# A change to a kernel

A Trainium2 kernel in raw Bass. Each change is traced through the code before it is run; then its result is given, and at the end why.

## The inputs

From the reference program:

~~~python
D_MODEL = 1024
BATCH = 1
SEQ = 256
DEPTH = 2
GRID_W = 64
CTX_LEN = 256
N_MIXERS = 2
POOL_WINDOWS = (2, 4, 8, 16)
POOL_GROUP = D_MODEL // len(POOL_WINDOWS)
DN_HEADS = 8
DN_DK = D_MODEL // DN_HEADS
DN_DV = D_MODEL // DN_HEADS
DN_CONV = 5
DN_CHUNK = 64
DN_HK = DN_HEADS * DN_DK
DN_HV = DN_HEADS * DN_DV
DN_PROJ = 2 * DN_HK + 2 * DN_HV + 4 * DN_HEADS
N_GROUPS = 4
EXPERTS_PER_GROUP = 4
N_EXPERTS = N_GROUPS * EXPERTS_PER_GROUP
TOP_K = 2
D_EXPERT = D_MODEL // 4
DEEPNORM_ALPHA = (2.0 * DEPTH) ** 0.25
DEEPNORM_BETA = (8.0 * DEPTH) ** -0.25
LN_EPS = 1e-5
N_POOL_LAYERS = (DEPTH + 1) // 2
N_DN_LAYERS = DEPTH // 2
kernel_name = "hybrid_pool_deltanet_moe_prefix_dit"
~~~

The reference program's inputs, by name, type and shape:

~~~text
x: float32 [1, 256, 1024]
c: float32 [1, 1024]
ctx: float32 [1, 256, 1024]
c_ctx: float32 [1024]
w_mod: float32 [2, 1024, 6144]
b_mod: float32 [2, 6144]
ln_g: float32 [2, 2, 1024]
ln_b: float32 [2, 2, 1024]
pool_w: float32 [1, 4, 256, 256]
pool_scale: float32 [1, 1024]
dn_w_in: float32 [1, 1024, 4128]
dn_conv: float32 [1, 5, 3072]
dn_a_log: float32 [1, 2, 8]
dn_dt_bias: float32 [1, 2, 8]
dn_norm: float32 [1, 128]
dn_w_out: float32 [1, 1024, 1024]
w_router: float32 [1024, 16]
b_router: float32 [16]
w_gate: float32 [2, 16, 1024, 256]
w_up: float32 [2, 16, 1024, 256]
w_down: float32 [2, 16, 256, 1024]
~~~

## The kernel

This version passes the check below. Parts that the changes do not touch are left out, as marked.

~~~python
import math
from contextlib import ExitStack
import concourse.bass as bass
from concourse import mybir
F32 = mybir.dt.float32
I32 = mybir.dt.int32
U32 = mybir.dt.uint32
ALU = mybir.AluOpType
ACT = mybir.ActivationFunctionType
AXX = mybir.AxisListType.X
P = 128
D = 1024
KD = D // P
# ... lines 14 to 17 left out
HALF = P // 2
# ... lines 19 to 33 left out
HEADS = 8
# ... lines 35 to 43 left out
COL = P // QUAD
# ... lines 45 to 99 left out
    v.rows = v.rows_flat.rearrange("p (n k) -> p k n", k=KD)
# ... lines 101 to 149 left out
def build(nc, in_x, in_c, in_ctx, in_c_ctx, in_w_mod, in_b_mod,
# ... lines 151 to 154 left out
    with ExitStack() as ctx:
# ... lines 156 to 158 left out
        def s(name):
            if name not in sems:
                sems[name] = ctx.enter_context(nc.semaphore(name))
            return sems[name]
# ... lines 163 to 186 left out
        def sp_mod(sp, q, k0=0, k1=KD):
# ... lines 188 to 207 left out
        def pe_mod_spread(pe, q, which):
            pe.wait_ge(s("mod_summed"), q + 1)
            for j in range(QUAD):
# ... lines 211 to 213 left out
                rows = slice(j * COL, j * COL + 2)
                pe.matmul(m.ps[:, 1 + j % 2, :], v.spread[which][rows, :], m.sums[rows, q % 2, :], start=True, stop=True
                          ).then_inc(s("mod_spread"), 1)
        def dve_mod(dve, q):
            dve.wait_ge(s("mod_mm"), KD * (q + 1))
            dve.wait_ge(s(f"mod_b{q % 2}"), 16 * QUAD * (q // 2 + 1))
            dve.tensor_tensor(m.sums[:, q % 2, :], m.ps[:, 0, :], m.sums[:, q % 2, :], ALU.add).then_inc(s("mod_summed"), 1)
        def act_mod(act, q):
            for j in range(QUAD):
                n = QUAD * (q % NQ) + j
                act.wait_ge(s("mod_spread"), QUAD * q + j + 1)
                act.copy(m.mod[:, n * BANK:(n + 1) * BANK], m.ps[:, 1 + j % 2, :]).then_inc(s("mod_ready"), 1)
        def dve_norm(dve, tag, n, xt, y, y_wait, gate, mod_next, ln_wait):
# ... lines 227 to 235 left out
            dve.scalar_tensor_tensor(out=x, in0=x, scalar=ALPHA, in1=tmp, op0=ALU.mult,
                                     op1=ALU.add).then_inc(s("ln_summed"), 1)
# ... lines 238 to 252 left out
            dve.tensor_tensor(x, tmp, m.ln[:, 1, :], ALU.add).then_inc(s("ln_x"), 1)
            if mod_next is not None:
                dve_modulate(dve, tag, n, xt, n, mod_next)
        def dve_modulate(dve, tag, n, xt, ht, which):
# ... lines 257 to 260 left out
            dve.scalar_tensor_tensor(out=h, in0=mod_vec(which[1]), scalar=1.0, in1=m.x[:, xt, :],
                                     op0=ALU.add, op1=ALU.mult).then_inc(s("ln_h_scaled"), 1)
            dve.wait_ge(s("ln_h_scaled"), hc + 1)
            dve.tensor_tensor(h, h, mod_vec(which[0]), ALU.add).then_inc(s("ln_h"), 1)
# ... lines 265 to 312 left out
        def pe_router(pe, L, beside=lambda: None):
# ... lines 314 to 336 left out
            T, E = L.tiles, N_EXPERTS
# ... lines 338 to 357 left out
        def act_router(act, L):
# ... lines 359 to 365 left out
            act.copy(v.logits_T[:, 0:L.tiles * P], m.ps[0:N_EXPERTS, 4, 0:L.tiles * P]).then_inc(s("router_logits_T"), 1)
# ... lines 367 to 370 left out
        def dve_router(dve, L):
            t_ = L.tag
            T, E, G, Q = L.tiles, N_EXPERTS, N_GROUPS, PER_GROUP
            def did(ins):
                route_steps[0] += 1
                ins.then_inc(s("route_step"), 1)
# ... lines 377 to 431 left out
            dve.tensor_scalar(v.tiles_wide, v.ones[0:E, :], v.expert_tiles, None, ALU.add).then_inc(s("router_tiles"), 1)
# ... lines 433 to 476 left out
            for c in range(2):
# ... lines 478 to 481 left out
                ins = dve.tensor_reduce(v.weights[:, c, 0:T], masked, AXX, ALU.add)
# ... lines 483 to 492 left out
                else:
                    ins.then_inc(s("router_weights"), 1)
# ... lines 495 to 536 left out
        def act_moe(act, L):
            t_ = L.tag
            act.activation(m.c_silu[:, :], m.c_rows[:, :], ACT.Silu)
            def copied(u):
                act.copy(v.rows_flat, v.rows_in[u]).then_inc(s(t_ + "rows_copied"), 1)
            def tile(j, u, first=False):
# ... lines 543 to 546 left out
                act.wait_ge(s(t_ + f"rows{u}"), 16 * j + 32)
# ... lines 548 to 551 left out
                act.copy(v.y_tile[u], m.ps[:, B_DOWN, :]).then_inc(s(t_ + f"y_tile{u}"), 1)
# ... lines 553 to 577 left out
        def pool_moe(pool, L):
# ... lines 579 to 583 left out
            def rows(u, at):
                pool.indirect_dma_start(v.rows_in[u], None, h_dram, bass.IndirectOffsetOnAxis(m.row_now[:, at:at + 1], 0)
                                        ).then_inc(s(t_ + f"rows{u}"), 16)
# ... lines 587 to 615 left out
            for u in range(2):
                pool.wait_ge(s(t_ + f"rows{u}"), 16 * pairs + 32)
# ... lines 618 to 640 left out
        def dve_back(dve, L, t):
# ... lines 642 to 644 left out
            dve.scalar_tensor_tensor(out=y, in0=v.back[:, t, 1, :], scalar=v.weights[:, 1, t:t + 1], in1=y, op0=ALU.mult,
                                     op1=ALU.add).then_inc(s("y_mixed"), 1)
            dve.wait_ge(s("y_mixed"), n)
        def pe_pool(pe, beside, between, after):
            for c in range(KD):
# ... lines 650 to 654 left out
                for t in range(MT):
                    for g in range(2):
                        rows = slice(g * HALF, (g + 1) * HALF)
# ... lines 658 to 674 left out
        def act_pool(act):
            for c in range(KD):
                act.wait_ge(s("pooled"), c + 1)
                for g in range(2):
                    act.copy(m.hT[:, c, :].rearrange("p (t g n) -> p t g n", t=MT, g=2)[:, :, g, :],
# ... lines 680 to 682 left out
        TT = (CTX + SEQ) // P
        CT = CTX // P
        ORDER = ((0, 1, 2, 3), (1, 0, 3, 2))
        DIRS = (0, 1)
        SYS = 2 * TT
        BLK = 32
        NB = P // BLK
        NV = 2 * HEADS
        W_TAB = TT * NV
        a = m.arena
        at = [0]
        def take(n, shape=None, **kw):
            r = a[:, at[0]:at[0] + n]
            at[0] += n
            return r.rearrange(shape, **kw) if shape else r
        taps = take(128)
        w_ab = take(256, "p (k n) -> p k n", k=KD)
        gc, eg, gc_signed, lnb, bdec_b, g_last, total, to_end = [take(W_TAB) for _ in range(8)]
        gates, soft = take(2 * W_TAB), take(2 * W_TAB)
        col = take(HEADS * SYS, "p (h s) -> p h s", h=HEADS)
        tab = take(HEADS * 3 * TT, "p (h k t) -> p h k t", h=HEADS, k=3)
        beta_b = take(HEADS * TT, "p (h t) -> p h t", h=HEADS)
        dt_b, a_neg = take(16), take(16)
        pad = [take(2 * 260, "p (s n) -> p s n", s=2), take(2 * 260, "p (s n) -> p s n", s=2),
               take(260, "p (s n) -> p s n", s=1)]
        kT = [take(512) for _ in range(2)]
        exp_q = take(512, "p (d n) -> p d n", d=2)
        qT_dec = [take(256) for _ in range(2)]
        N = [take(1024, "p (s n) -> p s n", s=SYS) for _ in range(2)]
# ... lines 712 to 717 stand in the diff
        rest = [take(128) for _ in range(2)]
        v_new = [take(128) for _ in range(2)]
        v_dec = rest
        z_silu = [take(256, "p (t n) -> p t n", t=XT) for _ in range(3)]
        o_rows = take(256, "p (t n) -> p t n", t=XT)
        squares_k, squares_q, squares_o = take(512), take(256), take(256)
        M = take(1024, "p (j n) -> p j n", j=BLK)
        U = take(256, "p (q n) -> p q n", q=8)
        U_part = take(256, "p (q n) -> p q n", q=8)
        norm_g = take(1)
        ss_k, ss_q, ss_o = take(4), take(2), take(2)
        length, over = take(8), take(8)
        ss_eps, over_k2 = take(4), [take(4) for _ in range(2)]
        of_head = [take(20) for _ in range(2)]
        assert at[0] <= 15360, at[0]
        free = m.h.rearrange("p t n -> p (t n)")
        v_rows = [[free[:, (2 * b + d) * 512:(2 * b + d + 1) * 512].rearrange("p (t n) -> p t n", t=TT) for d in DIRS]
# ... lines 735 to 738 left out
        conv_rows = P6.rearrange("p s n -> p (s n)")[0:CONV_ROWS, 0:P]
        abT = exp_q.rearrange("p d n -> p (d n)")[0:2 * NV, :]
# ... lines 741 to 748 stand in the diff
        def vec(x, t, d, h):
            c = t * NV + d * HEADS + h
            return x[:, c:c + 1]
        A_DECAY, A_COUNT, A_ADD, A_VALUE = 0, 4, 8, 12
        def lengths_at(h, k):
            return 6 * h + k if h < HEADS else 6 * HEADS + (h - HEADS) + 1
        def n_exp_at(h, k):
            return k if h == 0 else 6 * h - 4 + k
        def q_exp_at(x, k):
            return 6 * x + (4 if x + 1 < HEADS else 2) + k
        def keys_at(h, k):
            return k if h == 0 else 3 * h - 1 + k
        def queries_at(x):
            return keys_at(x + 1, 3) if x + 1 < HEADS else keys_at(x, 4)
        def roots_at(x):
            return sum(made(y) + closed(y) + (1 + XT) * leaves(y) for y in range(-1, x + 1))
# ... lines 765 to 769 left out
        RP = marks([(k, st, d) for st in range(TT) for k in ("kS", "v", "S") for d in DIRS
                    if not (k == "kS" and st == 0) and not (k == "S" and st == TT - 1)])
        RD = marks([(k, st, d) for st in range(TT) for k, ds in (("r", DIRS), ("vd", (0,)), ("vn", (0,)), ("S", DIRS))
# ... lines 773 to 780 left out
        def bank_sys(n, at, width):
            return m.ps[:, n, at:at + SYS * width].rearrange("p (s n) -> p s n", s=SYS)
        def act_dn_small(act):
# ... lines 784 to 786 left out
            act.dma_start(dt_b, in_dn_dt_bias[0].rearrange("d h -> (d h)").partition_broadcast(P)).then_inc(s("dn_small"), 16)
            act.dma_start(a_neg, in_dn_a_log[0].rearrange("d h -> (d h)").partition_broadcast(P)).then_inc(s("dn_small"), 16)
            act.dma_start(norm_g, in_dn_norm[0].rearrange("(p a) -> p a", a=1)).then_inc(s("dn_small"), 16)
        def sp_head(sp, h):
# ... lines 791 to 824 stand in the diff
            def then(ins):
                n[0] += 1
                ins.then_inc(s("block_step"), 1)
                pool.wait_ge(s("block_step"), n[0])
            pool.wait_ge(s("m_in"), 80 * (h + 1))
            then(pool.tensor_tensor(U, U, v.strict_rows, ALU.mult))
            for j in range(1, BLK - 1):
                q = (j - 1) // 4 + 1
                part = U_part[:, 0:q, 0:BLK - 1 - j]
                then(pool.tensor_tensor(part, U[:, 0:q, j:j + 1].to_broadcast([P, q, BLK - 1 - j]),
                                        M[:, j, j + 1:BLK].unsqueeze(1).to_broadcast([P, q, BLK - 1 - j]), ALU.mult))
                then(pool.tensor_tensor(U[:, 0:q, j + 1:BLK], U[:, 0:q, j + 1:BLK], part, ALU.subtract))
            pool.tensor_tensor(U, v.eye_rows, U, ALU.subtract).then_inc(s("block_step"), 1)
        def proj_made(h, j):
            return 4 * h + (1, 2, 4, 3)[j]
        def pe_project(pe, h, j, k0=0, k1=KD):
            if k0 == 0:
                pe.wait_ge(s(f"head_w{h % 2}"), 64 * (h // 2 + 1))
                if h >= 1 and j == 0:
                    pe.wait_ge(s("pad"), 3 * h)
# ... lines 845 to 851 stand in the diff
                               start=(k == 0), stop=(k == KD - 1))
            if k1 == KD:
                mm.then_inc(s("proj"), 1)
# ... lines 855 to 861 left out
        def act_pad(act, h, j):
            act.wait_ge(s("proj"), proj_made(h, j))
            if h >= 1:
                act.wait_ge(s("conv_step"), 3 * TAPS * (h - 1) + TAPS * (j + 1))
            n = 2 if j < 2 else 1
            act.copy(pad[j][:, :, 2:2 + SEQ], bank(6 + j % 2)[:, 0:n * SEQ].rearrange("p (s n) -> p s n", s=n)
                     ).then_inc(s("pad"), 1)
        def conv_out(h, j):
            return (kT[h % 2], vT, qT[h % 2])[j]
        def dve_conv(dve, h, j, c0=0, c1=TAPS):
            n = 2 if j < 2 else 1
            if c0 == 0:
# ... lines 874 to 876 left out
                if j != 1 and h >= 2:
                    dve.wait_ge(s("o_done"), h - 1)
            out = conv_out(h, j).rearrange("p (s n) -> p s n", s=n)
            chunk = (HEADS, 2 * HEADS, 0)[j]
            for c in range(c0, c1):
                tap = taps[:, h + c * 3 * HEADS + chunk:h + c * 3 * HEADS + chunk + 1]
                src = pad[j][:, :, c:c + SEQ]
                if c == 0:
                    ins = dve.tensor_scalar(out, src, tap, None, ALU.mult)
                else:
                    dve.wait_ge(s("conv_step"), 3 * TAPS * h + TAPS * j + c)
                    ins = dve.scalar_tensor_tensor(out=out, in0=src, scalar=tap, in1=out, op0=ALU.mult, op1=ALU.add)
                ins.then_inc(s("conv_step"), 1)
# ... lines 890 to 922 left out
            mm.then_inc(s("v_turned"), 1)
        def act_squares_k(act, h):
# ... lines 925 to 931 stand in the diff
            if h >= 2:
                act.wait_ge(s("o_done"), h - 1)
            act.copy(k_rows[h % 2], bank4(6)).then_inc(s("k_length"), 1)
# ... lines 935 to 945 left out
                               ).then_inc(s("root"), 1)
        def act_roots(act, x):
# ... lines 948 to 954 stand in the diff
                act.activation(length[:, 4:6], ss_q, ACT.Sqrt, bias=P * L2_EPS, scale=float(P)).then_inc(s("root"), 1)
# ... lines 956 to 970 stand in the diff
                act.wait_ge(s("n_args"), SYS * h + TT * (d + 1))
                act.activation(part, part, ACT.Exp).then_inc(s("exps"), 1)
# ... lines 973 to 978 left out
        def dve_roots(dve, x):
            lo = 0 if made(x) else 4 if closed(x) else 6
            hi = 8 if leaves(x) else 6 if closed(x) else 4
# ... lines 982 to 986 left out
            if made(x):
                h = x + 1
                if h >= 2:
                    dve.wait_ge(s("v_rows"), 2 * TT * (h - 1))
                value = of_head[h % 2][:, A_VALUE:A_VALUE + 2 * TT]
# ... lines 992 to 998 stand in the diff
            dve.wait_ge(s("lengths"), lengths_at(h, 2))
            dve.wait_ge(s("keys_mm"), keys_at(h, 2))
            for d in DIRS:
                dve.wait_ge(s("exps"), n_exp_at(h, d + 1))
                for t in range(TT):
                    tile = N[h % 2][:, d * TT + t, :]
# ... lines 1005 to 1010 stand in the diff
                dve.wait_ge(s("o_done"), h)
            for d in DIRS:
                for t in range(XT):
                    dve.tensor_scalar(QK[d][:, t, :], along[h % 2][:, d, CT + t, :], vec(gc, CT + t, d, h), 0.0,
                                      (ALU.subtract, ALU.add)[d], (ALU.min, ALU.max)[d]).then_inc(s("q_ready"), 1)
        def act_exp_q(act, h):
            for d in DIRS:
                act.wait_ge(s("q_ready"), 10 * h + 2 * (d + 1))
                act.activation(QK[d], QK[d], ACT.Exp, scale=(1.0, -1.0)[d]).then_inc(s("exps"), 1)
            for d in DIRS:
                act.activation(exp_q[:, d, :].rearrange("p (t n) -> p t n", t=XT), along[h % 2][:, d, CT:TT, :], ACT.Exp,
                               scale=(1.0, -1.0)[d]).then_inc(s("exps"), 1)
        def dve_query_decays(dve, h):
            for d in DIRS:
                dve.wait_ge(s("exps"), q_exp_at(h, d + 1))
                seen = (v.upper_in, v.lower_in)[d]
                dve.tensor_tensor(QK[d], QK[d], seen.unsqueeze(1).to_broadcast([P, XT, P]), ALU.min).then_inc(s("q_ready"), 1)
            dve.wait_ge(s("exps"), q_exp_at(h, 4))
            for d in DIRS:
                dve.scalar_tensor_tensor(out=qT_dec[d], in0=qT[h % 2], scalar=-1.0, in1=exp_q[:, d, :], op0=ALU.mult,
                                         op1=ALU.mult).then_inc(s("q_ready"), 1)
        def dve_queries(dve, h):
            dve.wait_ge(s("keys_mm"), queries_at(h))
            for d in DIRS:
# ... lines 1035 to 1037 left out
        def act_values(act, h, t):
            if t == 0:
                act.wait_ge(s("v_turned"), h + 1)
                act.wait_ge(s("lengths"), lengths_at(h, 6))
                if h >= 2:
                    act.wait_ge(s("rec_done"), len(RD) * (h - 1))
                    act.wait_ge(s("o_done"), h - 1)
# ... lines 1045 to 1052 left out
                           ).then_inc(s("z_silu"), 1)
        def quarter(k):
# ... lines 1055 to 1070 stand in the diff
            for u in range(SYS):
                for k in range(2):
                    one, two = quarter(2 * k), quarter(2 * k + 1)
                    mm = pe.matmul(m.ps[two, k, u * BLK:(u + 1) * BLK], N[h % 2][one, u, two], V[one, u, one],
                                   start=True, stop=True)
            mm.then_inc(s("join_mm"), 1)
        def minus_p5(eng, h, k):
            eng.wait_ge(s("join_mm"), 6 * h + 1)
# ... lines 1079 to 1086 stand in the diff
                    if u < TT or k == 1:
                        mm = pe.matmul(m.ps[one, 2 + k, u * BLK:(u + 1) * BLK], P5[two, u, :], W[two, u, two],
                                       start=True, stop=True)
                    if u >= TT or k == 0:
# ... lines 1091 to 1096 stand in the diff
            act.copy(W[quarter(0), 0:TT, quarter(1)], bank_sys(2, 0, BLK)[quarter(0), 0:TT]).then_inc(s("joined"), 1)
        def dve_closed32(dve, h):
            dve.wait_ge(s("join_mm"), 6 * h + 2)
# ... lines 1100 to 1106 stand in the diff
                    u = d * TT + t
                    mm = pe.matmul(m.ps[two, d, t * HALF:(t + 1) * HALF], N[h % 2][one, u, two], V[one, u, one],
# ... lines 1109 to 1113 left out
            return (P6[two, d * TT:(d + 1) * TT, :],
                    m.ps[two, d, 0:TT * HALF].rearrange("p (t n) -> p t n", t=TT))
# ... lines 1116 to 1122 stand in the diff
                        mm = pe.matmul(m.ps[one, 2, t * HALF:(t + 1) * HALF], P6[two, u, :], W[two, u, two], start=True, stop=True)
                    else:
                        mm = pe.matmul(m.ps[two, 3, t * HALF:(t + 1) * HALF], W[two, u, two], P6[two, u, :], start=True, stop=True)
                mm.then_inc(s("join_mm"), 1)
        def closed64(eng, h, d):
            eng.wait_ge(s("join_mm"), 6 * h + 5 + d)
            one, two = HALVES
            rows = (one, two)[d]
            out = W[one, 0:TT, two] if d == 0 else V[two, TT:SYS, one]
            return out, m.ps[rows, 2 + d, 0:TT * HALF].rearrange("p (t n) -> p t n", t=TT)
        def pe_recur(pe, h, fill):
            rd = lambda key: pe.wait_ge(s("rec_done"), len(RD) * h + RD[key])
# ... lines 1135 to 1143 stand in the diff
                    tile = slice(t * P, (t + 1) * P)
                    if st >= 1:
# ... lines 1146 to 1150 left out
                for d in DIRS:
                    t = ORDER[d][st]
                    if st >= CT:
                        if st == CT:
# ... lines 1155 to 1161 stand in the diff
                    t = ORDER[d][st]
                    if st >= 1:
                        rd(("r", st, d))
                    pe.matmul(bank(2 * d + 1)[:, 0:P], (W, V)[d][:, d * TT + t, :], rest[d] if st else v_rows[b][d][:, t, :],
                              start=True, stop=True).then_inc(s("rec_mm"), 1)
                fill()
                for d in DIRS:
# ... lines 1169 to 1173 left out
                for d in DIRS:
# ... lines 1175 to 1181 left out
            mm.then_inc(s("o_done"), 1)
        def dve_recur(dve, h, fill):
            rp = lambda key: dve.wait_ge(s("rec_mm"), len(RP) * h + RP[key])
            own = lambda key: dve.wait_ge(s("rec_done"), len(RD) * h + RD[key])
            done = lambda ins: ins.then_inc(s("rec_done"), 1)
            b = h % 2
            dve.wait_ge(s("lengths"), lengths_at(h, 6))
            for st in range(TT):
                for d in DIRS:
                    t = ORDER[d][st]
                    if st >= 1:
                        rp(("kS", st, d))
                        done(dve.scalar_tensor_tensor(out=rest[d], in0=bank(2 * d)[:, 0:P],
                                                      scalar=vec(eg, t, 0, h) if d == 0 else scalar(h, A_DECAY, t),
                                                      in1=v_rows[b][d][:, t, :], op0=ALU.mult, op1=ALU.add))
# ... lines 1197 to 1202 left out
                for d in DIRS:
# ... lines 1204 to 1213 left out
        def act_recur(act, h, fill):
            for st in range(TT):
# ... lines 1216 to 1219 left out
                if st >= CT:
                    act.copy(v_new[1], bank(3)[:, 0:P]).then_inc(s("rec_act"), 1)
                fill(st)
        def act_output_rows(act, h):
            act.wait_ge(s("o_done"), h + 1)
# ... lines 1225 to 1235 left out
        def pe_output(pe, h):
            pe.wait_ge(s("o_gated"), XT * (h + 1))
            pe.wait_ge(s("z_silu"), min(h + 3, HEADS))
# ... lines 1239 to 1244 left out
        def made(x):
            return x + 1 < HEADS
        def closed(x):
            return 0 <= x < HEADS
        def leaves(x):
            return 1 <= x <= HEADS
# ... lines 1251 to 1259 stand in the diff
                sp_blocks_in(sp, x + 1)
                sp.wait_ge(s("proj"), proj_made(x + 1, 2))
                if x + 3 < HEADS:
# ... lines 1263 to 1272 stand in the diff
                pe_project_z(pe, x + 1)
                pe_project(pe, x + 1, 2, 0, KD // 2)
            if closed(x):
                pe_join32(pe, x)
            if made(x):
                pe_project(pe, x + 1, 2, KD // 2, KD)
            if closed(x):
# ... lines 1280 to 1282 left out
            if closed(x):
                pe_join64(pe, x)
                pe_close64(pe, x)
            k = [-1 if made(x) else 0]
            def part():
                if k[0] < 0:
                    pe_values(pe, x + 1)
                elif x + 2 < HEADS and k[0] < KD:
                    pe_project(pe, x + 2, 0, k[0], k[0] + 1)
                k[0] += 1
            if closed(x):
                pe_recur(pe, x, part)
        def act_step(act, x):
# ... lines 1296 to 1317 stand in the diff
            if closed(x):
                act_closed32(act, x)
            if made(x):
                act_pad(act, x + 1, 2)
            if closed(x):
# ... lines 1323 to 1325 left out
            if closed(x):
                scaled(closed64(act, x, 0), 1.0)
            if made(x):
                act_conv(act, x + 1, 1)
# ... lines 1330 to 1337 stand in the diff
                for st in range(TT):
                    beside_recur(st)
            if x + 2 < HEADS:
                act_pad(act, x + 2, 0)
            if closed(x):
                act_output_rows(act, x)
        def dve_step(dve, x):
            if x < 0:
                dve_n_args(dve, 0)
            if closed(x):
                dve_q_args(dve, x)
            if made(x):
                dve_conv(dve, x + 1, 0)
            if closed(x):
                dve_query_decays(dve, x)
            if made(x):
# ... lines 1354 to 1356 left out
            if closed(x):
                dve_turn_blocks(dve, x)
                out, p = minus_p5(dve, x, 1)
                dve.tensor_scalar(out, p, -1.0, None, ALU.mult).then_inc(s("joined"), 1)
            if made(x):
# ... lines 1362 to 1365 left out
            if closed(x):
                dve_closed32(dve, x)
            if made(x):
                dve_conv(dve, x + 1, 1, 3, 4)
            if closed(x):
                out, p = joined64(dve, x, 1)
                dve.tensor_scalar(out, p, -1.0, None, ALU.mult).then_inc(s("joined"), 1)
            if made(x):
                dve_conv(dve, x + 1, 1, 4, TAPS)
            if closed(x):
                out, w = closed64(dve, x, 1)
                dve.tensor_copy(out, w).then_inc(s("joined"), 1)
                dve_queries(dve, x)
# ... lines 1379 to 1386 stand in the diff
                for st in range(TT):
                    beside_recur(st)
        def pe_dn_setup(pe):
            for n in range(2 * MT):
                t, half = divmod(n, 2)
# ... lines 1392 to 1418 left out
        def act_dn_setup(act):
            for n in range(2 * MT):
                t, half = divmod(n, 2)
                act.wait_ge(s("dn_turned"), n + 1)
                src = m.ps[:, 6 + n % 2, :].rearrange("p (k n) -> p k n", k=4)
                for seg, c in ((CTX, 0), (0, HALF)):
                    act.copy(m.hT[:, 4 * half:4 * half + 4, seg + t * HALF:seg + (t + 1) * HALF], src[:, :, c:c + HALF]
                             ).then_inc(s("dn_hT"), 1)
            act.wait_ge(s("dn_setup_mm"), 1)
            act.copy(taps[:, 0:CONV_ROWS], bank(5)[:, 0:CONV_ROWS]).then_inc(s("dn_setup_rows"), 1)
            act.wait_ge(s("dn_setup_mm"), 2)
            act.copy(abT, m.ps[0:2 * NV, 3, :]).then_inc(s("dn_setup_rows"), 1)
# ... lines 1431 to 1437 left out
        def act_dn_exps(act):
            act.wait_ge(s("dn_setup_mm"), 5)
            act.copy(gcT, bank(5)[0:W_TAB, 0:P]).then_inc(s("dn_setup_rows"), 1)
# ... lines 1441 to 1446 left out
        def dve_dn_setup(dve):
# ... lines 1448 to 1450 left out
            def then(ins):
                n[0] += 1
                ins.then_inc(s("dn_step"), 1)
# ... lines 1454 to 1475 left out
            for d in DIRS:
                then(dve.tensor_scalar(by_tile(gc_signed)[:, :, d * HEADS:(d + 1) * HEADS],
                                       three[:, d, :, d * HEADS:(d + 1) * HEADS], (1.0, -1.0)[d], None, ALU.mult))
# ... lines 1479 to 1481 left out
            then(dve.tensor_tensor(col[:, :, 0:TT], by_head(lnb, 0), by_head(gc, 0), ALU.subtract))
            then(dve.tensor_tensor(col[:, :, TT:SYS], by_head(lnb, 1), by_head(gc, 1), ALU.add))
            then(dve.tensor_copy(tab[:, :, 0, :], col[:, :, TT:SYS]))
            then(dve.tensor_copy(tab[:, :, 1, :], by_head(lnb, 0)))
            then(dve.tensor_copy(beta_b, by_head(lnb, 1)))
            dve.tensor_tensor(tab[:, :, 2, :], by_head(lnb, 0), by_head(to_end, 0), ALU.add).then_inc(s("dn_gates"), 1)
            dve.wait_ge(s("soft_step"), 9)
            dve.wait_ge(s("dn_setup_rows"), 1)
        def pe_dn_out(pe):
            pe.wait_ge(s("w_out"), 32)
            pe.wait_ge(s("out_copied"), HEADS)
            for t in range(XT):
                for half in range(2):
                    for h in range(HEADS):
                        mm = pe.matmul(bank(2 * t + half), oT[:, h, t * P:(t + 1) * P],
                                       w_out[h // 4][:, h % 4, half * BANK:(half + 1) * BANK],
                                       start=(h == 0), stop=(h == HEADS - 1))
# ... lines 1499 to 1501 left out
        def ln_loads(act, layer, sub):
            act.dma_start(m.ln[:, 0, :], in_ln_g[layer, sub].partition_broadcast(P)).then_inc(s("ln_vec"), 16)
            act.dma_start(m.ln[:, 1, :], in_ln_b[layer, sub].partition_broadcast(P)).then_inc(s("ln_vec"), 16)
        @block.sync
        def _(sp):
# ... lines 1507 to 1527 left out
            for t in range(XT):
                sp.dma_start(m.x[HALF:P, 2 * t, :], m.x[0:HALF, 2 * t + 1, :]).then_inc(s("x_moved"), 16)
# ... lines 1530 to 1539 stand in the diff
            sp.dma_start(w_out[1], in_dn_w_out[0][4 * P:8 * P, :].rearrange("(h p) n -> p h n", p=P)).then_inc(s("w_out"), 16)
            for x in range(HEADS):
# ... lines 1542 to 1552 left out
        def _(pool):
            pool_moe(pool, L0)
# ... lines 1555 to 1562 stand in the diff
            act.dma_start(m.c_rows[0:KD, :], in_c[0].rearrange("(k p) -> k p", p=P)).then_inc(s("c_loaded"), 16)
            act.dma_start(m.c_rows[KD:2 * KD, :], in_c_ctx.rearrange("(k p) -> k p", p=P)).then_inc(s("c_loaded"), 16)
# ... lines 1565 to 1568 left out
            act.dma_start(v.pool_scale, in_pool_scale[0].partition_broadcast(P)).then_inc(s("pool_vectors"), 16)
            ln_loads(act, 0, 0)
            act.dma_start(v.w_router, in_w_router.rearrange("(k p) e -> p k e", p=P)).then_inc(s("small_loads"), 16)
            act.dma_start(v.b_router, in_b_router.partition_broadcast(P)).then_inc(s("small_loads"), 16)
# ... lines 1573 to 1591 left out
            act_pad(act, 0, 0)
# ... lines 1593 to 1596 left out
            for x in range(HEADS + 1):
# ... lines 1598 to 1650 left out
        def _(dve):
# ... lines 1652 to 1656 left out
            def first_h(tag, biased):
                dve.wait_ge(s("mod_ready"), biased)
                for t in range(MT):
                    h = m.h[:, t, :]
                    dve.scalar_tensor_tensor(out=h, in0=mod_vec(SCALE1), scalar=1.0, in1=m.x[:, t, :],
                                             op0=ALU.add, op1=ALU.mult).then_inc(s(tag + "scaled"), 1)
                    dve.wait_ge(s(tag + "scaled"), t + 1)
                    dve.tensor_tensor(h, h, mod_vec(SHIFT1), ALU.add).then_inc(s(tag + "h"), 1)
# ... lines 1665 to 1697 left out
            dve.wait_ge(s("x_moved"), 32)
# ... lines 1699 to 1757 left out
~~~

## The check

Each version is built for the chip and then run in the instruction-level simulator with its race detector on. The run must end, and the outputs must be finite and agree with the reference within bounds. A version can fail by a data race, a semaphore race, a deadlock, NaN or inf, wrong values, a read of memory that it has not written, or a refusal by the build. The simulator fills memory that was never written with NaN and refuses most reads of bytes that still belong to an earlier tile.

## Change 1, to the kernel above

~~~diff
--- before.py
+++ after.py
@@ -712,6 +712,8 @@
         W = take(1024, "p (s n) -> p s n", s=SYS)
         V = take(1024, "p (s n) -> p s n", s=SYS)
         QK = [take(256, "p (t n) -> p t n", t=XT) for _ in range(2)]
+        N_diag = take(256, "p (s n) -> p s n", s=SYS)
+        W_diag = take(256, "p (s n) -> p s n", s=SYS)
         P5 = take(256, "p (s n) -> p s n", s=SYS)
         P6 = take(512, "p (s n) -> p s n", s=SYS)
         state = [take(128) for _ in range(2)]
@@ -741,8 +743,8 @@
         gcT = P5.rearrange("p s n -> p (s n)")[0:TT * NV, 0:P]
         along = [m.x[:, 1 + 2 * b, :].rearrange("p (d t n) -> p d t n", d=2, t=TT) for b in range(2)]
         gc_dram = nc.dram_tensor("decay_rows", (TT * NV, P), F32).ap()
-        n_dram = nc.dram_tensor("blocks", (NB, SYS, BLK, BLK), F32).ap()
-        w_dram = nc.dram_tensor("inverted_blocks", (NB, SYS, BLK, BLK), F32).ap()
+        n_dram = nc.dram_tensor("blocks", (SYS, NB, BLK, BLK), F32).ap()
+        w_dram = nc.dram_tensor("inverted_blocks", (SYS, NB, BLK, BLK), F32).ap()
         oT = m.mod[:, 0:HEADS * SEQ].rearrange("p (h n) -> p h n", h=HEADS)
         head_w = [m.ring[:, 2 * b:2 * b + 2, :].rearrange("p a (c k n) -> p (a c) k n", c=2, k=KD) for b in range(2)]
         w_out = [m.ring[:, 2 * b:2 * b + 2, :].rearrange("p a (c n) -> p (a c) n", c=2) for b in (0, 2)]
@@ -791,34 +793,30 @@
             w = in_dn_w_in[0].rearrange("(k p) n -> p k n", p=P)
             for j, c in enumerate((1, 2, 0, 3)):
                 sp.dma_start(head_w[h % 2][:, j, :, :], w[:, :, c * D + h * P:c * D + (h + 1) * P]).then_inc(s(f"head_w{h % 2}"), 16)
-        def sp_along(sp, h):
+        def pool_along(pool, h):
             if h >= 2:
-                sp.wait_ge(s("exps"), q_exp_at(h - 2, 4))
+                pool.wait_ge(s("exps"), q_exp_at(h - 2, 4))
             rows = gc_dram.rearrange("(t d h) n -> h d t n", t=TT, d=2)[h]
             for d in DIRS:
-                sp.dma_start(along[h % 2][:, d], rows[d].partition_broadcast(P)).then_inc(s(f"along{h % 2}"), 16)
+                pool.dma_start(along[h % 2][:, d], rows[d].partition_broadcast(P)).then_inc(s(f"along{h % 2}"), 16)
         def sp_blocks_out(sp, h):
-            sp.wait_ge(s("n_mat"), 2 * (h + 1))
-            for k in range(NB):
-                r = slice(k * BLK, (k + 1) * BLK)
-                sp.dma_start(n_dram[k].rearrange("s r c -> r s c"), N[h % 2][r, :, r]).then_inc(s("n_out"), 16)
+            sp.wait_ge(s("n_mat"), 3 * (h + 1))
+            sp.wait_ge(s("k_length"), 6 * (h + 1))
+            sp.dma_start(n_dram.rearrange("s k r c -> (k r) s c"), N_diag).then_inc(s("n_out"), 16)
         def sp_blocks_in(sp, h):
-            sp.wait_ge(s("n_out"), 16 * NB * (h + 1))
+            sp.wait_ge(s("n_out"), 16 * (h + 1))
             for g in range(4):
-                sp.dma_start(M[g * BLK:(g + 1) * BLK, :, :], n_dram.rearrange("k s r c -> (k s) r c")).then_inc(s("m_in"), 16)
-            sp.dma_start(U, n_dram.rearrange("k s (q g) c -> g (k s) q c", g=4)).then_inc(s("m_in"), 16)
+                sp.dma_start(M[g * BLK:(g + 1) * BLK, :, :], n_dram.rearrange("s k r c -> (s k) r c")).then_inc(s("m_in"), 16)
+            sp.dma_start(U, n_dram.rearrange("s k (q g) c -> g (s k) q c", g=4)).then_inc(s("m_in"), 16)
         def sp_inverse_out(sp, h):
             sp.wait_ge(s("block_step"), STEPS * (h + 1))
-            sp.dma_start(w_dram.rearrange("k s (q g) c -> g (k s) q c", g=4), U).then_inc(s("u_out"), 16)
+            sp.dma_start(w_dram.rearrange("s k (q g) c -> g (s k) q c", g=4), U).then_inc(s("u_out"), 16)
         def sp_inverse_in(sp, h):
             sp.wait_ge(s("u_out"), 16 * (h + 1))
             if h >= 1:
-                sp.wait_ge(s("o_done"), h)
-            else:
-                sp.wait_ge(s("w_clear"), 2)
-            for k in range(NB):
-                r = slice(k * BLK, (k + 1) * BLK)
-                sp.dma_start(W[r, :, r], w_dram[k].rearrange("s r c -> r s c")).then_inc(s("w_base"), 16)
+                sp.wait_ge(s("v_base"), h)
+                sp.wait_ge(s("joined"), 11 * (h - 1) + 3)
+            sp.dma_start(W_diag, w_dram.rearrange("s k r c -> (k r) s c")).then_inc(s("w_base"), 16)
         STEPS = 2 + 2 * (BLK - 2)
         def pool_invert(pool, h):
             n = [STEPS * h]
@@ -845,7 +843,7 @@
                 if h >= 1 and j == 1:
                     pe.wait_ge(s("v_rows"), 2 * TT * h)
                 if j == 2:
-                    pe.wait_ge(s("k_length"), 5 * (h + 1))
+                    pe.wait_ge(s("k_length"), 6 * h + 5)
             n0 = 0 if j < 2 else CTX
             for k in range(k0, k1):
                 mm = pe.matmul(bank(6 + j % 2)[:, 0:CTX + SEQ - n0], head_w[h % 2][:, j, k, :], m.hT[:, k, n0:CTX + SEQ],
@@ -925,7 +923,7 @@
             act.wait_ge(s("keys_mm"), keys_at(h, 1))
             if h >= 1:
                 act.wait_ge(s("lengths"), lengths_at(h - 1, 2))
-                act.wait_ge(s("k_length"), 5 * h)
+                act.wait_ge(s("k_length"), 6 * h)
             for t in range(TT):
                 act.activation(squares_k[:, t * P:(t + 1) * P], bank(6)[:, t * P:(t + 1) * P], ACT.Square,
                                accum_out=ss_k[:, t:t + 1]).then_inc(s("k_length"), 1)
@@ -948,7 +946,7 @@
             if x >= 0:
                 act.wait_ge(s("lengths"), lengths_at(x, 6))
             if made(x):
-                act.wait_ge(s("k_length"), 5 * (x + 1) + TT)
+                act.wait_ge(s("k_length"), 6 * (x + 1) + TT)
                 act.activation(length[:, 0:4], ss_k, ACT.Sqrt, bias=L2_EPS).then_inc(s("root"), 1)
             if closed(x):
                 act.wait_ge(s("q_length"), XT * (x + 1))
@@ -956,15 +954,16 @@
             if leaves(x):
                 act.wait_ge(s("root"), roots_at(x) - 1)
                 act.activation(length[:, 6:8], ss_o, ACT.Sqrt, bias=L2_EPS, scale=1.0 / P).then_inc(s("root"), 1)
-        def dve_n_args(dve, h):
+        def dve_n_args(dve, h, u0=0, u1=SYS):
             dve.wait_ge(s(f"along{h % 2}"), 32 * (h // 2 + 1))
             if h >= 2:
-                dve.wait_ge(s("n_out"), 16 * NB * (h - 1))
+                dve.wait_ge(s("n_mat"), 3 * (h - 1))
+                dve.wait_ge(s("k_length"), 6 * (h - 1))
                 dve.wait_ge(s("join_mm"), 6 * (h - 2) + 4)
-            for d in DIRS:
-                for t in range(TT):
-                    dve.tensor_scalar(N[h % 2][:, d * TT + t, :], along[h % 2][:, d, t, :], col[:, h, d * TT + t:d * TT + t + 1],
-                                      0.0, ALU.add, ALU.min).then_inc(s("n_args"), 1)
+            for u in range(u0, u1):
+                d, t = divmod(u, TT)
+                dve.tensor_scalar(N[h % 2][:, u, :], along[h % 2][:, d, t, :], col[:, h, u:u + 1], 0.0, ALU.add, ALU.min
+                                  ).then_inc(s("n_args"), 1)
         def act_exp_n(act, h):
             for d in DIRS:
                 part = N[h % 2][:, d * TT:(d + 1) * TT, :]
@@ -992,7 +991,7 @@
                 dve.tensor_copy(value[:, 0:TT], length[:, 0:4]).then_inc(s("lengths"), 1)
                 dve.tensor_tensor(value[:, TT:2 * TT], over[:, 0:4], beta_b[:, h, :], ALU.mult).then_inc(s("lengths"), 1)
         def dve_n(dve, h):
-            dve.wait_ge(s("k_length"), 5 * h + TT)
+            dve.wait_ge(s("k_length"), 6 * h + TT)
             dve.tensor_scalar(ss_eps, ss_k, L2_EPS, None, ALU.add).then_inc(s("lengths"), 1)
             dve.wait_ge(s("lengths"), lengths_at(h, 1))
             dve.reciprocal(over_k2[h % 2], ss_eps).then_inc(s("lengths"), 1)
@@ -1005,6 +1004,19 @@
                     ins = dve.scalar_tensor_tensor(out=tile, in0=tile, scalar=over_k2[h % 2][:, t:t + 1],
                                                    in1=bank4(5)[:, t, :], op0=ALU.mult, op1=ALU.mult)
                 ins.then_inc(s("n_mat"), 1)
+            if h >= 1:
+                dve.wait_ge(s("n_out"), 16 * h)
+            dve.wait_ge(s("n_mat"), 3 * h + 2)
+            for k in (0, 1):
+                ins = dve.tensor_copy(N_diag[quarter(k), :, :], N[h % 2][quarter(k), :, quarter(k)])
+            ins.then_inc(s("n_mat"), 1)
+        def act_diagonal(act, h):
+            if h >= 1:
+                act.wait_ge(s("n_out"), 16 * h)
+            act.wait_ge(s("n_mat"), 3 * h + 2)
+            for k in (2, 3):
+                ins = act.copy(N_diag[quarter(k), :, :], N[h % 2][quarter(k), :, quarter(k)])
+            ins.then_inc(s("k_length"), 1)
         def dve_q_args(dve, h):
             dve.wait_ge(s(f"along{h % 2}"), 32 * (h // 2 + 1))
             if h >= 1:
@@ -1055,16 +1067,18 @@
             return slice(k * BLK, (k + 1) * BLK)
         HALVES = (slice(0, HALF), slice(HALF, P))
         def dve_turn_blocks(dve, h):
-            dve.wait_ge(s("w_base"), 16 * NB * (h + 1))
+            dve.wait_ge(s("w_base"), 16 * (h + 1))
             if h >= 1:
                 dve.wait_ge(s("o_done"), h)
+            else:
+                dve.wait_ge(s("w_clear"), 2)
             for k in range(NB):
                 r = quarter(k)
-                ins = dve.transpose(V[r, :, r], W[r, :, r])
+                ins = dve.transpose(V[r, :, r], W_diag[r, :, :])
             ins.then_inc(s("v_base"), 1)
         def pe_join32(pe, h):
             pe.wait_ge(s("v_base"), h + 1)
-            pe.wait_ge(s("n_mat"), 2 * (h + 1))
+            pe.wait_ge(s("n_mat"), 3 * h + 2)
             if h >= 1:
                 pe.wait_ge(s("rec_done"), len(RD) * h)
                 pe.wait_ge(s("rec_act"), len(RA) * h)
@@ -1079,8 +1093,7 @@
             two = quarter(2 * k + 1)
             return P5[two], bank_sys(k, 0, BLK)[two]
         def pe_close32(pe, h):
-            pe.wait_ge(s("joined"), 10 * h + 2)
-            pe.wait_ge(s("w_base"), 16 * NB * (h + 1))
+            pe.wait_ge(s("joined"), 11 * h + 3)
             for u in range(SYS):
                 for k in range(2):
                     one, two = quarter(2 * k), quarter(2 * k + 1)
@@ -1091,6 +1104,15 @@
                         mm = pe.matmul(m.ps[two, 2 + k, (SYS + u) * BLK:(SYS + u + 1) * BLK], W[two, u, two], P5[two, u, :],
                                        start=True, stop=True)
             mm.then_inc(s("join_mm"), 1)
+        def act_place_blocks(act, h):
+            act.wait_ge(s("w_base"), 16 * (h + 1))
+            if h >= 1:
+                act.wait_ge(s("o_done"), h)
+            else:
+                act.wait_ge(s("w_clear"), 2)
+            for k in range(NB):
+                ins = act.copy(W[quarter(k), :, quarter(k)], W_diag[quarter(k), :, :])
+            ins.then_inc(s("joined"), 1)
         def act_closed32(act, h):
             act.wait_ge(s("join_mm"), 6 * h + 2)
             act.copy(V[quarter(1), :, quarter(0)], bank_sys(2, 256, BLK)[quarter(1)]).then_inc(s("joined"), 1)
@@ -1100,7 +1122,7 @@
             dve.tensor_copy(W[quarter(2), :, quarter(3)], bank_sys(3, 0, BLK)[quarter(2)]).then_inc(s("joined"), 1)
             dve.tensor_copy(V[quarter(3), TT:SYS, quarter(2)], bank_sys(3, 256, BLK)[quarter(3), TT:SYS]).then_inc(s("joined"), 1)
         def pe_join64(pe, h):
-            pe.wait_ge(s("joined"), 10 * h + 6)
+            pe.wait_ge(s("joined"), 11 * h + 7)
             one, two = HALVES
             for d in DIRS:
                 for t in range(TT):
@@ -1116,7 +1138,7 @@
         def pe_close64(pe, h):
             one, two = HALVES
             for d in DIRS:
-                pe.wait_ge(s("joined"), 10 * h + 8)
+                pe.wait_ge(s("joined"), 11 * h + 9)
                 for t in range(TT):
                     u = d * TT + t
                     if d == 0:
@@ -1135,9 +1157,9 @@
             ra = lambda key: pe.wait_ge(s("rec_act"), len(RA) * h + RA[key])
             by = lambda key: (rd, ra)[key[2]](key)
             b = h % 2
-            pe.wait_ge(s("joined"), 10 * h + 10)
+            pe.wait_ge(s("joined"), 11 * h + 11)
             pe.wait_ge(s("v_rows"), 2 * TT * (h + 1))
-            pe.wait_ge(s("k_length"), 5 * (h + 1))
+            pe.wait_ge(s("k_length"), 6 * h + 5)
             for st in range(TT):
                 for d in DIRS:
                     t = ORDER[d][st]
@@ -1155,7 +1177,7 @@
                             pe.wait_ge(s("q_length"), XT * (h + 1))
                             pe.wait_ge(s("q_ready"), 10 * (h + 1))
                             if h + 1 < HEADS:
-                                pe.wait_ge(s("n_mat"), 2 * (h + 2))
+                                pe.wait_ge(s("n_mat"), 3 * h + 5)
                         q = slice((t - CT) * P, (t - CT + 1) * P)
                         pe.matmul(bank(4 + t - CT)[:, 0:P], qT_dec[d][:, q], state[d], start=(st == CT), stop=False)
                 for d in DIRS:
@@ -1251,9 +1273,6 @@
         def sp_step(sp, x):
             if closed(x):
                 sp_inverse_out(sp, x)
-            if closed(x) and x + 2 < HEADS:
-                sp_along(sp, x + 2)
-            if closed(x):
                 sp_inverse_in(sp, x)
             if made(x):
                 sp_blocks_out(sp, x + 1)
@@ -1263,10 +1282,12 @@
                     sp_head(sp, x + 3)
                 elif x + 3 == HEADS:
                     sp.dma_start(w_out[0], in_dn_w_out[0][0:4 * P, :].rearrange("(h p) n -> p h n", p=P)).then_inc(s("w_out"), 16)
+        V_FIRST = 5
         def pe_step(pe, x):
             if made(x):
-                pe_project(pe, x + 1, 1)
+                pe_project(pe, x + 1, 1, 0, V_FIRST)
                 pe_keys(pe, x + 1)
+                pe_project(pe, x + 1, 1, V_FIRST, KD)
             if closed(x):
                 pe_queries(pe, x)
             if made(x):
@@ -1296,22 +1317,26 @@
             def scaled(out_in, k):
                 out, p = out_in
                 act.activation(out, p, ACT.Copy, scale=k).then_inc(s("joined"), 1)
-            if made(x) and x >= 0:
-                act_exp_n(act, x + 1)
             if closed(x):
                 act_exp_q(act, x)
             if made(x):
                 act_conv(act, x + 1, 0)
+            if x >= 0 and made(x):
+                act_squares_k(act, x + 1)
+                act_pad(act, x + 1, 1)
+            if x < 0:
                 act_pad(act, x + 1, 1)
                 act_squares_k(act, x + 1)
-            if x < 0:
                 act_exp_n(act, x + 1)
             if closed(x):
                 act_squares_q(act, x)
+            if made(x):
+                act_diagonal(act, x + 1)
             if leaves(x):
                 act_squares_o(act, x - 1)
             act_roots(act, x)
             if closed(x):
+                act_place_blocks(act, x)
                 scaled(minus_p5(act, x, 0), -1.0)
             if made(x):
                 act_z(act, x + 1)
@@ -1330,8 +1355,10 @@
             def beside_recur(st):
                 if made(x):
                     act_values(act, x + 1, st)
-                    if st == TT - 1:
+                    if st == TT - 2:
                         act_conv(act, x + 1, 2)
+                if st == TT - 1 and x + 2 < HEADS:
+                    act_exp_n(act, x + 2)
             if closed(x):
                 act_recur(act, x, beside_recur)
             else:
@@ -1379,8 +1406,8 @@
             def beside_recur(st):
                 if made(x) and st < 3:
                     dve_conv(dve, x + 1, 2, 2 * st, min(2 * st + 2, TAPS))
-                if st == 3 and x + 2 < HEADS:
-                    dve_n_args(dve, x + 2)
+                if x + 2 < HEADS and st < 3:
+                    dve_n_args(dve, x + 2, *((0, 2), (2, 5), (5, SYS))[st])
             if closed(x):
                 dve_recur(dve, x, beside_recur)
             else:
@@ -1530,10 +1557,6 @@
             sp_mod(sp, NQ + 2, 2, 6)
             sp.wait_ge(s("dn_setup_rows"), 3)
             sp.dma_start(gc_dram, gcT).then_inc(s("gc_rows"), 16)
-            sp.wait_ge(s("gc_rows"), 16)
-            sp.wait_ge(s("x_moved"), 32)
-            for h in range(2):
-                sp_along(sp, h)
             sp_mod(sp, NQ + 2, 6, KD)
             sp_step(sp, -1)
             sp.wait_ge(s("mod_mm"), 2 * KD * NQ)
@@ -1555,8 +1578,14 @@
             pool.wait_ge(s("ln_x"), 2 * MT)
             for x in (W, V):
                 pool.memset(x, 0.0).then_inc(s("w_clear"), 1)
+            pool.wait_ge(s("gc_rows"), 16)
+            pool.wait_ge(s("x_moved"), 32)
+            for h in range(2):
+                pool_along(pool, h)
             for h in range(HEADS):
                 pool_invert(pool, h)
+                if h + 2 < HEADS:
+                    pool_along(pool, h + 2)
             pool_moe(pool, L1)
         @block.scalar
         def _(act):
~~~

### Trace

Step 1. Hunks in order.
- Arena: adds `N_diag` and `W_diag`, 256 words each.
- `n_dram`, `w_dram`: block order becomes (SYS, NB, BLK, BLK).
- `sp_along` becomes `pool_along`. `sp_blocks_out` and `sp_inverse_in` use one DMA each through the new tiles. `n_out` and `w_base` become 16 per head.
- `k_length` becomes 6 per head, `n_mat` 3, `joined` 11.
- `dve_n_args` takes a range of u.
- `dve_n` and `act_diagonal` fill `N_diag`. `dve_turn_blocks` and `act_place_blocks` read `W_diag`.
- PE: value projection split at k=5 around `pe_keys`, banks 7 against 5 and 6.
- ACT: `act_exp_n` moves to the previous step, `act_squares_k` moves before the pad, `act_conv(.,2)` moves to st=2.
- DVE: `dve_n_args` spread over st 0..2.
- SP loses, and Pool gains, the waits on `gc_rows` and `x_moved`.

Step 2. Space, in words, with TT=4 and SYS=8. Through `dt_b, a_neg`: 128+256+512+256+64+96+32+32 = 1376. Pads 1300 give 2676, kT 3700, exp_q 4212, qT_dec 4724, N 6772, W and V 8820, QK 9332. The new tiles reach 9844. P5 10100, P6 10612, state 10868, rest and v_new 11380, z_silu 12148, o_rows 12404, squares 13428, M 14452, U and U_part 14964. The small ones add 1+8+16+12+40, giving 15041. The assert allows 15360, so it holds with 1276 bytes left. Tiles from P5 on shift by 512 words; views of other phases over them are left out.

Step 3. Do the DRAM views merge? In `"s k r c -> (k r) s c"`, k steps 1024 and r steps 32 with count 32, so they merge into 128 rows, matching `N_diag` [128,8,32]. In `(s k)`, s steps 4096 = 4*1024, giving 32 blocks. M, U and the way back use the same (s k) order, and the inversion treats every block alike. The SBUF side takes partitions from dim 0 only, as the Trainium skill's SBUF page requires.

Step 4. N_diag. `dve_n(h)` increments `n_mat` to 3h+1 and 3h+2, waits for 3h+2, copies quarters 0 and 1, and reaches 3h+3. ACT waits for 3h+2, copies quarters 2 and 3, and raises `k_length` from 6h+5 to 6h+6. SP waits for 3(h+1) and 6(h+1). All 128 partitions are written before the DMA. Reuse: both writers wait `n_out >= 16*h`, which is every earlier DMA in full. For h=0 nothing is outstanding. Operands are SBUF, 32 partitions, starts 0, 32, 64, 96: legal.

Step 5. Counts of `k_length`: squares end at 6h+4 and the row copy at 6h+5. `act_roots` and `dve_n` use 6h+TT, `pe_project` and `pe_recur` use 6h+5, and the next squares wait 6h. For h=1 that is 6, 10, 11, 12. Both `n_mat` waits on PE become 3h+2 forms, and 3h+5 is 3(h+1)+2. Consistent.

Step 6. Reuse of N by h+2. `dve_n_args(2)` waits `n_mat` 3, `k_length` 6 and `join_mm` 4. These cover both diagonal copies of head 0 and `pe_join64(0)`, the last printed reader of N. The dropped `n_out` wait is not needed, since the DMA no longer reads N. The ranges (0,2), (2,5), (5,8) give all 8 increments.

Step 7. `exps` order. Step -1: n(0) gives 1 and 2, n(1) at st=3 gives 3 and 4. Step 0: q(0) 5..8, n(2) 9 and 10. `n_exp_at(2,k)` = 8+k and `q_exp_at(1,k)` = 10+k. At the end n(7) is 39 and 40, q(6) 41..44, q(7) 45..48, matching 44+k. The formulas hold.

Step 8. Can Pool block the chain? After `pool_invert(h)`, `pool_along(h+2)` waits for exp_q(h), early in act step h. That needs q_args(h), whose rows came after invert(h-2). Inversion h+1 is needed only in step h+1. DVE's n_args(h+2) in step h needs invert(h), already required by that step's joins. ACT's exp_n at st=3 waits only on DVE fills of st 0..2. No cycle in printed lines; where DVE calls its fill is left out.

Step 9. `along` data. The initial Pool loads overwrite m.x slots 1 and 3 after `x_moved >= 32` and `gc_rows >= 16`. The `gc_rows` DMA was issued after SP saw `dn_setup_rows` 3, so SP's former ordering carries over. For h+2, the last exp of q(h) follows all uses of those rows. Two full DMAs per head give 32, and waits name 32*(h//2+1); the next pair starts only after the former was consumed, so partial counts cannot mix.

Step 10. W_diag. SP's write for h waits `v_base >= h` and `joined >= 11*(h-1)+3`. The first three `joined` increments of a head are ACT's placement, ACT's P5 and DVE's P5; closing copies need `pe_close32`, which waits for all three. So 3 means placement is done. The totals run 3, 7, 9, 11, and the next head's placement waits `o_done`, behind 11h+11. No mixed meeting is found.

Step 11. W and V blocks. ACT placement waits full `w_base`, plus `o_done` or `w_clear` 2; DVE's transpose waits likewise. `pe_join32` reads V only, after `v_base`. `pe_close32` first reads W after `joined` 11h+3, which replaces its dropped `w_base` wait. The DVE transpose works in 32x32 blocks, so [32,8,32] from `W_diag` is right.

Step 12. Does w_dram suffer, with SP overwriting it for h+1 during the read of h? SP waits `proj_made(h+1,2)` in step h; PE reaches that after `pe_join32(h)`, after `v_base`, after `w_base`. Ordered. n_dram for h+1 is written after `block_step` of h, which needs all of `m_in`.

Step 13. Diagonal before roots on ACT: would DVE run `dve_roots(x)` first and wait for ever? Call lines are left out, but `lengths_at(h,1)` and `(h,2)` belong to `dve_n` and 4..6 to the roots, so `dve_n(x+1)` comes first. It needs squares_k(x+1), earlier on ACT, and exp_n(x+1), from the step before. The wait ends.

Step 14. The PE split. k 0..4 and 5..7 accumulate in bank 7 with start only at k=0; the printed consumers of `pe_keys` use banks 5 and 6, so another bank's start clears nothing here. `proj` still rises after k=7. squares_k before pad 1 suits PE issuing keys before the end of the projection. `pe_keys` itself is left out; a wait there on pad 1 would block, but nothing printed suggests one.

Step 15. `act_conv(x+1,2)` at st=2 needs the fifth tap, issued by DVE at st=2 (range 4 to 5). The ACT write of `v_dec` for that st precedes the fill, so DVE is not starved.

Step 16. Weighing: no fault found. The riskiest new access is SP's overwrite of `W_diag` while ACT and DVE may still read it; `sp.wait_ge(s("joined"), 11 * (h - 1) + 3)` with the `v_base` wait closes it. The remaining risk is in left-out lines: other arena views over the shifted tiles, and the waits of `pe_keys`. The forecast is a pass.

Verdict before the run: it passes the check (chance of passing: 83 in 100).

### Result

The version passed the check.

## Why change 1 passed

A near version failed with a data race:

~~~text
RaceCondition: Serialization hazard (Pool instruction with Q7 core 0 reading SBUF partitions 32-47 then Pool instruction with Q7 core 2 reading SBUF partitions 32-47): the earlier instruction is Pool instruction #181 and engine Pool is only synchronized with Pool instructions through #177 when the current instruction issues; two Q7 cores both reading, or both writing, the same 16 SBUF partitions at the same time can corrupt data and hang the Pool engine (seen on trn2 hardware). Make the Pool engine wait for the earlier instruction's completion before it issues the current one.
Earlier instruction:
[cut]
~~~

From that version to this one (the hunks that bear on the fault; 4 others are left out):

~~~diff
--- before.py
+++ after.py
@@ -816,18 +816,9 @@
             if h >= 1:
                 sp.wait_ge(s("v_base"), h)
-                sp.wait_ge(s("block_step"), (STEPS + NB) * h)
+                sp.wait_ge(s("joined"), 11 * (h - 1) + 3)
             sp.dma_start(W_diag, w_dram.rearrange("s k r c -> (k r) s c")).then_inc(s("w_base"), 16)
-        def pool_place_blocks(pool, h):
-            pool.wait_ge(s("w_base"), 16 * (h + 1))
-            if h >= 1:
-                pool.wait_ge(s("o_done"), h)
-            else:
-                pool.wait_ge(s("w_clear"), 2)
-            for k in range(NB):
-                r = quarter(k)
-                pool.tensor_copy(W[r, :, r], W_diag[r, :, :]).then_inc(s("block_step"), 1)
         STEPS = 2 + 2 * (BLK - 2)
         def pool_invert(pool, h):
-            n = [(STEPS + NB) * h]
+            n = [STEPS * h]
             def then(ins):
                 n[0] += 1
@@ -1103,6 +1094,5 @@
             return P5[two], bank_sys(k, 0, BLK)[two]
         def pe_close32(pe, h):
-            pe.wait_ge(s("joined"), 10 * h + 2)
-            pe.wait_ge(s("block_step"), (STEPS + NB) * (h + 1))
+            pe.wait_ge(s("joined"), 11 * h + 3)
             for u in range(SYS):
                 for k in range(2):
@@ -1115,4 +1105,13 @@
                                        start=True, stop=True)
             mm.then_inc(s("join_mm"), 1)
+        def act_place_blocks(act, h):
+            act.wait_ge(s("w_base"), 16 * (h + 1))
+            if h >= 1:
+                act.wait_ge(s("o_done"), h)
+            else:
+                act.wait_ge(s("w_clear"), 2)
+            for k in range(NB):
+                ins = act.copy(W[quarter(k), :, quarter(k)], W_diag[quarter(k), :, :])
+            ins.then_inc(s("joined"), 1)
         def act_closed32(act, h):
             act.wait_ge(s("join_mm"), 6 * h + 2)
@@ -1338,4 +1337,5 @@
             act_roots(act, x)
             if closed(x):
+                act_place_blocks(act, x)
                 scaled(minus_p5(act, x, 0), -1.0)
             if made(x):
@@ -1587,5 +1587,4 @@
                 if h + 2 < HEADS:
                     pool_along(pool, h + 2)
-                pool_place_blocks(pool, h)
             pool_moe(pool, L1)
         @block.scalar
~~~

The riskiest piece is the placement of the inverted 32x32 blocks into `W`. This version does it in `act_place_blocks`, using `act.copy(W[quarter(k), :, quarter(k)], W_diag[quarter(k), :, :])`, which no Q7 core runs. What stays on Pool in the head loop is `pool_invert`, whose printed operands all start at partition 0 and span 128 partitions, plus DMAs. Each core therefore keeps the same 16 partitions from one compute instruction to the next.

The near version ran `pool.tensor_copy(W[r, :, r], W_diag[r, :, :])` on Pool. The cores are counted from the operand's start, so for `quarter(1)` core 0 reads partitions 32-47. The next full-width Pool instruction reads the same partitions with core 2. That is likely the first `tensor_tensor(U, U, v.strict_rows, ALU.mult)` of the next inversion, since the later instruction is cut from the message. The copies incremented `block_step`, but Pool waited only on `m_in` before that instruction. The message puts the earlier instruction at #181 and synchronization at #177.

The deciding rule is the message's: two cores may not both read the same 16 partitions without a completion wait. The GPSIMD page adds that consecutive Pool instructions are no barrier between cores.

The move also needs its order kept. `pe_close32` waits for `11 * h + 3`, a count that includes the ACT placement, and `sp_inverse_in` waits for `11 * (h - 1) + 3` before it refills `W_diag`.

On a chip. No chip run of this version is shown, and a pass in the simulator leaves that open.

The trace in hindsight. The forecast was right. Steps 10 and 11 decided it: the counts 3, 7, 9, 11 recompute, and the placement is ordered before both `pe_close32` and the refill of `W_diag`. No step's conclusion is found false, though step 13 is inexact for x = -1: there `act_exp_n(act, x + 1)` runs in the same step, before `act_diagonal`, and not in the step before. The trace never asked which Q7 core serves which partitions; step 8 treated Pool only as a possible deadlock, so the near version's hazard stayed unexamined. Steps 2, 8, 13 and 14 rested partly on left-out lines: the other arena views, the place of DVE's fill, the call order of `dve_n`, and the waits of `pe_keys`. The pass settles those doubts for the simulator.

To carry over. When small copies are placed on Pool beside full-width Pool instructions, work out from each operand's start partition which Q7 core touches which 16 partitions, and look for a Pool wait on completion wherever the core changes.
